# A change to a kernel

A Trainium2 kernel in raw Bass. Each change is traced through the code before it is run; then its result is given, and at the end why.

## The inputs

From the reference program:

~~~python
D_MODEL = 1024
BATCH = 1
SEQ = 512
DEPTH = 1
CHUNK = 64
N_META = 16
N_PAD = CHUNK - N_META
EPS = 1e-6
SSD_EXPAND = 2
SSD_D_INNER = SSD_EXPAND * D_MODEL
SSD_HEAD_DIM = 64
SSD_N_HEADS = SSD_D_INNER // SSD_HEAD_DIM
SSD_N_GROUPS = 8
SSD_HEADS_PER_GROUP = SSD_N_HEADS // SSD_N_GROUPS
SSD_D_STATE = 128
SSD_CONV_W = 4
SSD_CONV_DIM = SSD_D_INNER + 2 * SSD_N_GROUPS * SSD_D_STATE
SC_WIDTH = D_MODEL
SC_CONV_W = 3
N_BRANCH = 2
PEER_HEADS = 8
PEER_N_KEYS = 128
PEER_N_EXPERTS = PEER_N_KEYS * PEER_N_KEYS
PEER_D_KEY = 256
PEER_HALF = PEER_D_KEY // 2
PEER_TOPK = 16
PEER_BLOCK = CHUNK
PROJ_SIZES = (
    SSD_D_INNER,
    SSD_D_INNER,
    SSD_N_GROUPS * SSD_D_STATE,
    SSD_N_GROUPS * SSD_D_STATE,
    SSD_N_HEADS,
    SC_WIDTH,
    SC_WIDTH,
    SC_WIDTH,
    N_BRANCH * D_MODEL,
)
PROJ_TOTAL = sum(PROJ_SIZES)
N_HEADS_A = 8
N_KV_A = 2
HEAD_DIM_A = 64
WINDOW = 128
BLOCK = 128
N_HEADS_B = 8
QK_NOPE = 64
QK_ROPE = 32
V_DIM_B = 64
Q_LORA = 256
def setup_inputs(seed=0):
    out = dict(first_inputs(seed))
    for name, value in second_inputs(seed + 1).items():
        if name != "x":
            out[name + "_2"] = value
    return out
def setup_inputs(seed=0):
    import zlib
    import numpy as np
    out = dict(_drawn_inputs(seed))
    spreads = {}
    factors = {'ssd_conv_b': 3.0,
     'ssd_d': 3.41,
     'q_a_norm_2': 8.0,
     'kv_a_norm_2': 5.047,
     'post_norm_mix_2': 10.119,
     'pre_norm_mlp_2': 36.752,
     'post_norm_mlp_2': 52.94,
     'sinks_2': 7.207}
    for name, (base, spread) in spreads.items():
        noise = np.random.default_rng([zlib.crc32(name.encode()), seed]).standard_normal(out[name].shape)
        drawn = base * np.exp(spread * noise) if base else spread * noise
        out[name] = __import__('jax').numpy.asarray(drawn.astype(out[name].dtype))
    for name, factor in factors.items():
        out[name] = (out[name] * factor).astype(out[name].dtype)
    return out
~~~

## The kernel

This version passes the check below. Parts that the changes do not touch are left out, as marked.

~~~python
from collections import namedtuple
from contextlib import ExitStack
from itertools import accumulate
import concourse.bass as bass
import numpy as np
from concourse import mybir
F32 = mybir.dt.float32
BF16 = mybir.dt.bfloat16
I32 = mybir.dt.int32
U32 = mybir.dt.uint32
ALU = mybir.AluOpType
ACT = mybir.ActivationFunctionType
AX = mybir.AxisListType.X
ds = bass.ds
P = 128
D = 1024
KD = D // P
S = 512
NT = S // P
TT = 2
TOK = TT * P
META = 16
L = META + S
EPS = 1e-6
SLAB = 512
# ... lines 26 to 31 left out
HEADS, HDIM, GROUPS, STATE = 32, 64, 8, 128
HPG = HEADS // GROUPS
GW = HPG * HDIM
CONV_TAPS, SC_TAPS = 4, 3
# ... lines 36 to 45 left out
PH, NKEY, TOPK = 8, 128, 16
SLOTS = PH * TOPK
PAIR_ROWS = ((0, 1, 16, 0), (1, 4, 8, 16), (4, 8, 4, 40), (8, 16, 1, 56))
PAIRS = 64
HA, KVA, DA = 8, 2, 64
HB, NOPE, ROPE, VB = 8, 64, 32, 64
# ... lines 52 to 56 left out
SMALL_LOADS = 14
class Chain:
    def __init__(self, eng, sem):
        self.eng, self.sem, self.n = eng, sem, 0
    def mark(self, ins):
        ins.then_inc(self.sem, 1)
        self.n += 1
    def wait(self):
        self.eng.wait_ge(self.sem, self.n)
    def link(self, ins):
        self.mark(ins)
        self.wait()
# ... lines 69 to 72 left out
def _program(nc, t, out, top):
# ... lines 74 to 79 left out
    def sem(name, keep=False):
        s = nc.alloc_semaphore(unique(name))
        if not keep:
            in_stage.append(s)
        return s
# ... lines 85 to 94 left out
    def end_stage():
        stage[0] += 1
        for s in passed:
            nc.release_semaphore(s)
        passed[:] = in_stage
        in_stage.clear()
    def sbuf(ctx, name, shape, dt=F32):
        return ctx.enter_context(nc.sbuf_tensor(unique(name), shape, dt))
    def psum(ctx, name, shape, dt=F32):
        return ctx.enter_context(nc.psum_tensor(unique(name), shape, dt))
    small = Small(
        mix_gain=sbuf(top, "mix_gain", [P, KD]), mix2_gain=sbuf(top, "mix2_gain", [P, KD]),
        mlp_gain=sbuf(top, "mlp_gain", [P, KD]), ssd_gain=sbuf(top, "ssd_gain", [P, INNER // P]),
        sc_taps=sbuf(top, "sc_taps", [P, KD, SC_TAPS]), head_rows=sbuf(top, "head_rows", [P, 3, HEADS]),
        latent_gain=sbuf(top, "latent_gain", [P, 3]), sink=sbuf(top, "sink", [P, HA]),
        pos=sbuf(top, "pos", [P, NT], I32), freq=sbuf(top, "freq", [P, ROPE // 2]),
        count=sbuf(top, "count16", [P, TOPK]), far=sbuf(top, "far", [P, 2, P]))
    small_in, mix_gain_in = sem("small_in", keep=True), sem("mix_gain_in", keep=True)
    ident = sbuf(top, "ident", [P, P])
# ... lines 114 to 117 left out
    eps = sbuf(top, "eps", [P, 1])
# ... lines 119 to 147 left out
    frame = Frame(nc, t, sem, sbuf, psum, block, enter, leave, leave_sync)
    def norm_turn(tag, src, gain, dst, off, load=None, meta=None, row_gain_dram=None, keep=None, turn=True,
                  bg=None, ahead=(), constants=(), ready=None, room=None):
        n_tiles = src.shape[1]
        with ExitStack() as ctx:
            row_gain = sbuf(ctx, tag + "row_gain", [P, D]) if row_gain_dram is not None else None
            row_gain_in = sem(tag + "row_gain_in")
            if room is None:
                square = sbuf(ctx, tag + "square", [P, D])
                normed = keep if keep is not None else sbuf(ctx, tag + "normed", [P, n_tiles, D])
# ... lines 158 to 160 left out
            ss = sbuf(ctx, tag + "ss", [P, n_tiles + 1])
            root = sbuf(ctx, tag + "root", [P, n_tiles + 1])
            scale = sbuf(ctx, tag + "scale", [P, n_tiles + 1])
# ... lines 164 to 171 left out
            squared, scaled = sem(tag + "squared"), sem(tag + "scaled")
            turned_done, drained_act, drained_dve = (sem(tag + x) for x in ("turned", "drained_act", "drained_dve"))
# ... lines 174 to 196 left out
            def _(act):
# ... lines 198 to 200 left out
                for n, (x, _, i, rows) in enumerate(parts):
# ... lines 202 to 205 left out
                    act.activation(square[0:rows, :], x, ACT.Square,
                                   accum_out=ss[0:rows, i:i + 1]).then_inc(squared, 1)
                    act.wait_ge(squared, n + 1)
                    act.activation(root[0:rows, i:i + 1], ss[0:rows, i:i + 1], ACT.Sqrt, scale=1.0 / D,
                                   bias=eps[0:rows, :]).then_inc(root_ready, 1)
# ... lines 211 to 274 left out
    def first_slabs(tag, slots, weights):
        landed = [sem(f"{tag}_landed{i}", keep=True) for i in range(2)]
        return [(slots[i], weights[i], landed[i]) for i in range(2)]
# ... lines 278 to 304 left out
    experts = ExitStack()
    bg = Experts(nc, t, sem, experts, block, ident)
    chosen_ready = sem("chosen_ready", keep=True)
    first = ExitStack()
    with first:
# ... lines 310 to 329 left out
        def block_one(half, buffers, lend, bg, plans):
            M = 0 if half else META
            plans = iter(plans)
            def plan():
                if bg:
                    bg.plan(next(plans))
# ... lines 336 to 371 left out
            with ExitStack() as ctx:
                xT = uT[:, :, 0:TOK] if half else sbuf(ctx, "ffn_uT", [P, KD, TOK])
                slab = lend[4:6] or [sbuf(ctx, f"q_slab{i}", [P, KD, SLAB])[:] for i in range(2)]
                plan()
                keys, keys_in = sbuf(ctx, "keys", [P, 2 * PH, P]), sem("keys_in", keep=True)
                first = [(keys[:], t["peer_sub_keys"], keys_in)]
# ... lines 378 to 386 left out
        ring = bg.rows[:].rearrange("p r d -> p (r d)")
        spare = [ring[:, 0:2 * D].rearrange("p (m n) -> p m n", m=TT),
                 ring[:, 2 * D:2 * D + GROUPS * (META + TOK)].rearrange("p (g n) -> p g n", g=GROUPS),
                 ring[:, 5 * D:7 * D], ring[:, 7 * D:8 * D]] + [
                     ring[:, 8 * i * D // 2:8 * (i + 1) * D // 2].rearrange("p (k n) -> p k n", k=KD) for i in range(4)]
        block_one(0, [free[:, i * 512:(i + 1) * 512] for i in range(7)], spare, None, ())
        bg.start(0, u[0], part_h[0], chosen[0], weight[0], chosen_ready)
        block_one(1, [uT[:, i, 0:META + TOK - SC_TAPS + 1] for i in range(7)],
                  (part_h[1], tiles_of(u1[:])), bg, PLAN_ONE + (UNITS,))
        bg.start(1, u1, part_h[1], chosen1, weight1, chosen_ready)
# ... lines 397 to 403 stand in the diff
        with ExitStack() as ctx:
            gates2 = sbuf(ctx, "gates2", [P, 2 * KD, W])
            outs = sbuf(ctx, "attention_out", [P, (WA + HB * VB) // P, W])
            outA, outB = outs[:, 0:WA // P, :], outs[:, WA // P:, :]
            qaT = sbuf(ctx, "qaT", [P, WA // P, W])
            lora = sbuf(ctx, "lora", [P, T, LATENT - KVA * DA])
            kaT, latent, kbT, values = seen[half]
            kaT, kbT = (k[:, :, off * P:off * P + W] for k in (kaT, kbT))
# ... lines 412 to 434 stand in the diff
                latent_heads(frame, ident, eps, small, (small_in, 16 * SMALL_LOADS), lora, qbT, kbT, values, first, T, now)
                end_stage()
            slab = [sbuf(ctx, f"out2_slab{i}", [P, KD * SLAB]) for i in range(2)]
            landed = [sem(f"out2_landed{i}", keep=True) for i in range(2)]
            if now and first == 0:
                now.share_with_tensor(ctx, psum)
            plan()
# ... lines 442 to 444 left out
            end_stage()
            mixed2 = qbT[:].rearrange("p h n -> p (h n)").rearrange("p (m d) -> p m d", m=T)
            gain, gain_in = sbuf(ctx, "post_mix_gain", [P, D]), sem("post_mix_gain_in", keep=True)
            plan()
            merge_two(frame, slab, landed, outA, outB, gates2, mixed2, T, now,
                      [(gain[:], t["post_norm_mix_2"].partition_broadcast(P).rearrange("p a d -> p (a d)"), gain_in)])
            end_stage()
# ... lines 452 to 461 stand in the diff
            norm_turn("mlp_", x, small.mlp_gain, xT, 0, bg=now, ahead=first_two,
# ... lines 463 to 486 stand in the diff
    M = 0 if half else META
    W = M + TOK
    A = META + TOK if half else 0
    CONV = 4 * KD
    w_in = t["w_in"]
    with ExitStack() as ctx:
        slab = [sbuf(ctx, f"in_slab{i}", [P, KD, SLAB]) for i in range(2)]
        taps, bias, wdt = constants
# ... lines 495 to 497 left out
        bank = [psum(ctx, f"product{i}", [P, 512]) for i in range(4)]
        turned = [psum(ctx, f"x_turned{i}", [P, NT, P]) for i in range(2)]
# ... lines 500 to 502 left out
        landed = [sem(f"in_landed{i}") for i in range(2)]
# ... lines 504 to 525 left out
        def _(pe):
# ... lines 527 to 536 left out
            def z_tiles():
                for s in range(INNER // SLAB):
                    pe.wait_ge(landed[s % 2], 16 * (z_slab + s // 2 + 1))
                    for m in range(TT):
# ... lines 541 to 543 left out
                        at = A + M + m * P
# ... lines 545 to 568 left out
            for m in range(TT + (M > 0)):
                rows = P if m < TT else META
                at = A + M + m * P if m < TT else 0
# ... lines 572 to 580 left out
        def _(act):
# ... lines 582 to 585 left out
            def silu(n):
# ... lines 587 to 590 left out
                act.activation(dst, acc[n % 2], ACT.Silu, bias=bias[:, n:n + 1]).then_inc(act_done, 1)
# ... lines 592 to 657 left out
def scan(frame, consts, z, xs, xs_meta, bt, bt_meta, bf, cf, dt, state, rows, half, bg, gating=None):
    nc, t, sem, sbuf, psum, block, enter, leave, leave_sync = frame
    ident, identb, upper, ones, hidden, eps = consts
    M = 0 if half else META
    C = TT + (M > 0)
    N = GROUPS * TT
# ... lines 664 to 669 left out
    with ExitStack() as ctx:
# ... lines 671 to 684 left out
        square = sbuf(ctx, "y_square", [P, GW])
        ssq = sbuf(ctx, "y_ssq", [P, N])
        root = sbuf(ctx, "y_root", [P, N])
        scale = sbuf(ctx, "y_scale", [P, N])
# ... lines 689 to 710 left out
        squared, root_ready, scale_ready = sem("y_squared"), sem("y_root_ready"), sem("y_scale_ready")
# ... lines 712 to 952 left out
class Experts:
# ... lines 954 to 958 left out
    def __init__(self, nc, t, sem, ctx, block, ident):
        self.block, self.ident = block, ident
        self.tables = t["peer_u"][0], t["peer_v"][0]
        self.rows = ctx.enter_context(nc.sbuf_tensor("expert_rows", [P, self.RING, D], F32, side="right"))
        self.coef = ctx.enter_context(nc.sbuf_tensor("expert_coef", [P, TT, SLOTS], F32, side="right"))
        self.landed = [sem(f"rows_landed{i}", keep=True) for i in range(self.RING)]
        self.rows_used, self.gelu_ready, self.coef_ready, self.summed, self.complete, self.pe_used, self.diag_ready = (
            sem(x, keep=True) for x in ("rows_used", "gelu_ready", "coef_ready", "experts_summed", "experts_complete",
                                        "rows_used_by_pe", "diagonal_ready"))
# ... lines 968 to 976 left out
        section, at = divmod(r, SLOTS)
# ... lines 978 to 1002 left out
    def plan(self, n):
        self.base, self.goal = self.goal, min(self.goal + n, UNITS * len(self.halves))
# ... lines 1005 to 1080 left out
    def use_rest(self, dve):
        self.use(dve, self.goal - self.done)
def merge(frame, ident, uT, z, yT, gates, vT, h, small, half, bg):
    nc, t, sem, sbuf, psum, block, enter, leave, leave_sync = frame
    w_in = t["w_in"]
    KI = INNER // P
    W = SC_TAPS - 1 + TOK
# ... lines 1088 to 1090 left out
        slab = [sbuf(ctx, f"mix_slab{i}", [P, KD, SLAB]) for i in range(2)]
        gain, taps = small.ssd_gain, small.sc_taps
# ... lines 1093 to 1096 left out
        turned = [psum(ctx, f"y_turned{i}", [P, 2, TOK]) for i in range(4)]
        landed = [sem(f"mix_landed{i}") for i in range(2)]
        x_in = sem("x_again_in")
        product = sem("mix_product_done")
        turned_done, turned_used = sem("y_turned_done"), sem("y_turned_used")
        gates_used, sc_used, dve_used = sem("gates_used"), sem("sc_used"), sem("mix_dve_used")
        step = sem("mix_step")
# ... lines 1104 to 1283 left out
    nc, t, sem, sbuf, psum, block, enter, leave, leave_sync = frame
# ... lines 1285 to 1289 left out
        rest = sbuf(ctx, "score_rest", [P, TT, NKEY])
# ... lines 1291 to 1301 left out
        at = kept("best_at_float")
# ... lines 1303 to 1306 left out
        turned = [psum(ctx, f"keys_turned{i}", [P, 4, P]) for i in range(2)]
# ... lines 1308 to 1311 left out
        pos = kept("pairs_pos", U32).rearrange("p (h n) -> p h n", h=PH)
        bits = kept("pos_bits", U32).rearrange("p (a n) -> p a n", n=SLOTS)
        posf = kept("pos_float").rearrange("p (a n) -> p a n", n=SLOTS)
        part = kept("pos_parts").rearrange("p (a n) -> p a n", n=SLOTS)
        key_no = (room[:, 0:TOK] if bg else kept("key_no")).rearrange("p (k n) -> p k n", n=SLOTS)
        expsum = kept("route_expsum")
        product_done, turned_done, turned_used = sem("q_product_done"), sem("keys_turned_done"), sem("keys_turned_used")
        q_used, scores_done, scores_used, searched = (
            sem(x) for x in ("q_used", "scores_done", "scores_used", "searched"))
        step = sem("route_step")
# ... lines 1322 to 1505 left out
Q_LORA, KV_LORA = 256, 128
WA = HA * DA
LATENT = DA * KVA + Q_LORA + KV_LORA + ROPE
O2_QA = 2 * D
O2_KA = O2_QA + WA
O2_END = O2_KA + KVA * DA + LATENT
IN2_SLABS = (4, 0, 1, 2, 3)
def project_two(frame, xT, slab, landed, rest, rest_in, gates, qaT, kaT, latent, lora, T, bg):
    nc, t, sem, sbuf, psum, block, enter, leave, leave_sync = frame
    W = T * P
# ... lines 1516 to 1519 left out
        bank = [psum(ctx, f"in2_product{i}", [P, 512]) for i in range(4)]
        both = [b[:, 0:2 * W].rearrange("p (j n) -> p j n", j=2) for b in bank]
# ... lines 1522 to 1592 left out
    nc, t, sem, sbuf, psum, block, enter, leave, leave_sync = frame
# ... lines 1594 to 1604 left out
        gain, freq, pos_i = small.latent_gain, small.freq, small.pos[:, first:first + T]
        square = sbuf(ctx, "latent_square", [P, Q_LORA])
        ss = sbuf(ctx, "latent_ss", [P, T, 2])
        root = sbuf(ctx, "latent_root", [P, T, 2])
        scale = sbuf(ctx, "latent_scale", [P, T, 2])
        normed = sbuf(ctx, "latent_normed", [P, T, 3, P])
# ... lines 1611 to 1613 left out
        pos = sbuf(ctx, "pos", [P, T])
# ... lines 1615 to 1617 left out
        part = [sbuf(ctx, f"rope_part{i}", [P, T, HB, H2]) for i in range(4)]
        krot = sbuf(ctx, "k_rot", [P, T, ROPE])
        bank = [psum(ctx, f"lat_bank{i}", [P, 512]) for i in range(4)]
        lturn = [psum(ctx, f"lat_turned{i}", [P, NT, P]) for i in range(3)]
        w_in = sem("lat_w_in")
        squared, rooted, scaled, turned_done, latT_ready = (
            sem(x) for x in ("lat_squared", "lat_rooted", "lat_scaled", "lat_turned", "latT_ready"))
        product, q_ready, kv_ready, step = (sem(x) for x in ("lat_product", "q_tm_ready", "kv_tm_ready", "rope_step"))
# ... lines 1626 to 1772 left out
    nc, t, sem, sbuf, psum, block, enter, leave, leave_sync = frame
    T = x.shape[1]
    scaled_x = room[:, 0:T * D].rearrange("p (m d) -> p m d", m=T)
    normed = room[:, T * D:2 * T * D].rearrange("p (m d) -> p m d", m=T)
    with ExitStack() as ctx:
        ss, root, scale = (sbuf(ctx, "final_" + n, [P, T, 2]) for n in ("ss", "root", "scale"))
        bias = sbuf(ctx, "final_bias", [P, T])
        turned = [psum(ctx, f"mix2_turned{b}", [P, T, P]) for b in range(4)]
        row_gain_in, gained, squared, biased, rooted, step, done, turned_done, by_act, by_dve = (
            sem("final_" + n) for n in ("row_gain_in", "gained", "squared", "biased", "rooted", "step", "normed", "turned",
                                        "drained_act", "drained_dve"))
# ... lines 1784 to 1858 left out
def project_heads(frame, ident, eps, small, constants_in, xT, slab, landed, rest, rest_in, gates, qaT, kaT, latent, lora,
# ... lines 1860 to 1879 left out
    with ExitStack() as ctx:
        gain, freq, pos_i = small.latent_gain, small.freq, small.pos[:, first:first + 1]
        square = sbuf(ctx, "latent_square", [P, Q_LORA])
        ss, root, scale = (sbuf(ctx, "latent_" + n, [P, 2]) for n in ("ss", "root", "scale"))
        pos = sbuf(ctx, "pos", [P, 1])
# ... lines 1885 to 1887 left out
        bank = [psum(ctx, f"in2_product{i}", [P, 512]) for i in range(3)]
# ... lines 1889 to 1894 left out
        squared, rooted, scaled, turned_done, latT_ready = (
            sem("lat_" + n) for n in ("squared", "rooted", "scaled", "turned", "latT_ready"))
        head_done, q_ready, kv_ready, step = (sem(n) for n in ("lat_product", "q_tm_ready", "kv_tm_ready", "rope_step"))
# ... lines 1898 to 1911 left out
        def _(pe):
            enter(pe)
            def tiles(n, lhs):
# ... lines 1915 to 1967 left out
        def _(act):
# ... lines 1969 to 1975 left out
            for j in range(KVA):
                act.activation(twice[:, :, j, :].rearrange("p k (a d) -> p k a d", a=2),
                               rest[:, :, j * DA:(j + 1) * DA].unsqueeze(2).to_broadcast([P, KD, 2, DA]),
                               ACT.Copy).then_inc(twice_ready, 1)
# ... lines 1980 to 1982 left out
            act.activation(kaT, both[0], ACT.Copy).then_inc(drained, 1)
            act.wait_ge(product, QA)
            act.activation(lora[:, 0, 0:KR], bank[1][:, KVA * DA:], ACT.Copy)
            act.activation(latent[:, 0, :], bank[1][:, 0:KVA * DA], ACT.Copy).then_inc(drained, 1)
            act.wait_ge(drained, 2)
            for j, (a, w) in enumerate(((0, Q_LORA), (CKV, KV_LORA))):
                act.activation(square[:, 0:w], lora[:, 0, a:a + w], ACT.Square,
                               accum_out=ss[:, j:j + 1]).then_inc(squared, 1)
                act.wait_ge(squared, j + 1)
            for j, w in enumerate((Q_LORA, KV_LORA)):
                act.activation(root[:, j:j + 1], ss[:, j:j + 1], ACT.Sqrt, scale=1.0 / w, bias=eps[:]).then_inc(rooted, 1)
            for q in range(2):
                n = QA + q
                act.wait_ge(product, n + 1)
                act.activation(qaT[:, 2 * q:2 * q + 2, :], both[n % 3], ACT.Copy).then_inc(drained, 1)
# ... lines 1998 to 2001 left out
            act.wait_ge(turned_done, 1)
            for j in range(3):
                act.activation(latT[:, j, :], lturn[:, j, :], ACT.Copy, scale=gain[:, j:j + 1]).then_inc(latT_ready, 1)
            drain_gates(1)
            for side in range(2):
# ... lines 2007 to 2009 left out
                act.activation(values[:, 0, 4 * side:4 * side + 4, :], b[:, :, NOPE:], ACT.Copy).then_inc(kv_ready, 1)
            drain_gates(2)
            drain_gates(3)
            for n in range(0, 2 * HB, 2):
                act.wait_ge(head_turned, n + 1)
                act.activation(qbT[0:QB, n // 2, :], head_bank[n % 4][0:QB, 0:P], ACT.Copy).then_inc(head_used[0], 1)
# ... lines 2016 to 2019 left out
        def _(dve):
# ... lines 2021 to 2042 left out
            dve.wait_ge(rooted, 2)
# ... lines 2044 to 2046 left out
            dve.tensor_scalar(normed[:, 2, :], lora[:, 0, CKV:KR], scale[:, 1:2], None, ALU.mult).then_inc(scaled, 1)
# ... lines 2048 to 2050 left out
            def rotate(x, out, heads, parts, sem=None):
# ... lines 2052 to 2055 left out
                chain.wait()
# ... lines 2057 to 2064 left out
            chain.wait()
            dve.tensor_copy(k_tm[:, :, NOPE:], krot[:].unsqueeze(1).to_broadcast([P, HB, ROPE])).then_inc(kv_dve, 1)
            if bg:
                bg.use(dve, 6)
            for side in range(2):
                dve.wait_ge(head_done, side + 1)
                dve.tensor_copy(q_tm[:, 4 * side:4 * side + 4, :],
                                head_bank[side][:, 0:HB * QB // 2].rearrange("p (h d) -> p h d", d=QB)).then_inc(q_ready, 1)
# ... lines 2073 to 2076 left out
            for n in range(1, 2 * HB, 2):
                dve.wait_ge(head_turned, n + 1)
                dve.tensor_copy(kbT[0:QB, n // 2, :], head_bank[n % 4][0:QB, 0:P]).then_inc(head_used[1], 1)
            leave(dve)
            if bg:
                bg.use_rest(dve)
def attend(frame, consts, small, qaT, qbT, seen, outA, outB, first, T, bg, per, ahead):
# ... lines 2084 to 2091 stand in the diff
        return list(range(max(m - 1, 0), m + 1)) if kind == "A" else list(range(m + 1))
    with ExitStack() as ctx:
        pos_i, sink, far = small.pos[:, first:first + T], small.sink, small.far
        pos = sbuf(ctx, "pos2", [P, T])
        row_i = sbuf(ctx, "pos_row_i", [P, S], I32)
        row = sbuf(ctx, "pos_row", [P, S])
        dist = sbuf(ctx, "dist", [P, T, 2, P])
        neg = sbuf(ctx, "neg_dist", [P, T, 2, P])
        sink8 = sbuf(ctx, "sink_scaled", [P, HA])
# ... lines 2101 to 2110 left out
        row_in, step = sem("pos_row_in"), sem("att_step")
# ... lines 2112 to 2115 left out
        def _(sp):
            enter(sp)
            sp.dma_start(row_i[:], t["positions_2"].partition_broadcast(P).rearrange("p a n -> p (a n)")).then_inc(row_in, 16)
# ... lines 2119 to 2182 left out
        def _(act):
            enter(act)
            def exps(u):
# ... lines 2186 to 2195 left out
                act.activation(p_[u % 4][:, 0:n], src, ACT.Exp, bias=nb[:, u:u + 1], scale=scale,
                               accum_out=total[:, u:u + 1]).then_inc(exp_done, 1)
            def drain(u):
# ... lines 2199 to 2202 left out
                act.activation(pT[u % 2][:, 0:n], t_bank[u % 2][:, 0:n], ACT.Copy).then_inc(pt_ready, 1)
# ... lines 2204 to 2212 left out
                bg.diagonals(act, UNITS)
            leave(act)
            if bg:
                bg.activate(act)
        @block.vector
# ... lines 2218 to 2236 stand in the diff
                dve.wait_ge(s_done, u + 1)
                if kind == "A":
                    if u >= 2:
                        dve.wait_ge(exp_done, u - 1)
                    slope = 2.0 ** (-8.0 * (h + 1) / HA)
                    far = dist[:, m].rearrange("p k n -> p (k n)")[:, 2 * P - n:]
                    chain.mark(dve.tensor_copy(e[u % 2][:, n:n + 1], sink8[:, h:h + 1]))
# ... lines 2244 to 2246 left out
                    dve.tensor_scalar(nb[:, u:u + 1], top_[:, u:u + 1], -SA, None, ALU.mult).then_inc(stat, 1)
# ... lines 2248 to 2257 left out
            def out(u):
# ... lines 2259 to 2261 left out
                o = outA if kind == "A" else outB
                dve.tensor_copy(o[side, h // 2, m * P:(m + 1) * P], o_bank[u % 2][side, 0:P]).then_inc(out_done, 1)
            for u in range(N + 5):
                if u < N:
                    stats(u)
                if 0 <= u - 1 < N:
# ... lines 2268 to 2273 stand in the diff
            if bg:
                bg.use_rest(dve)
def merge_two(frame, slab, landed, outA, outB, gates, mixed, T, bg, ahead):
    nc, t, sem, sbuf, psum, block, enter, leave, leave_sync = frame
    KW = WA // P
    W = T * P
    with ExitStack() as ctx:
        slab = slab + [sbuf(ctx, "out2_slab2", [P, KD * SLAB])]
        bank = [psum(ctx, f"out2_product{i}", [P, 512]) for i in range(4)]
# ... lines 2283 to 2325 left out
        def _(dve):
            enter(dve)
            for n in range(KD):
# ... lines 2329 to 2332 left out
                else:
# ... lines 2334 to 2336 left out
                    dve.tensor_tensor(o, o, g, ALU.add).then_inc(drained, 1)
# ... lines 2338 to 2343 left out
        def _(act):
            enter(act)
            for n in range(KD, KD + 2 * T):
                act.wait_ge(product, n + 1)
                i, m = (n - KD) // T, (n - KD) % T
                act.activation(mixed[:, m, i * SLAB:(i + 1) * SLAB], bank[n % 4][:],
                               ACT.Copy).then_inc(drained, 1)
# ... lines 2351 to 2353 left out
def norm_add(frame, tag, src, gain, gain_in, h, eps, bg, out=None, ready=None):
    nc, t, sem, sbuf, psum, block, enter, leave, leave_sync = frame
    T = src.shape[1]
    with ExitStack() as ctx:
        square = sbuf(ctx, tag + "square", [P, D])
        term = [sbuf(ctx, f"{tag}term{i}", [P, D]) for i in range(2)]
        ss, root, scale = (sbuf(ctx, tag + x, [P, T]) for x in ("ss", "root", "scale"))
        squared, rooted, step, added, stored = (
            sem(tag + x) for x in ("squared", "rooted", "step", "added", "stored"))
        @block.sync
        def _(sp):
            enter(sp)
            if out is not None:
                for m in range(T):
                    sp.wait_ge(added, m + 1)
                    sp.dma_start(out[m * P:(m + 1) * P, :], h[:, m, :]).then_inc(stored, 16)
                sp.wait_ge(stored, 16 * T)
# ... lines 2371 to 2376 left out
        def _(act):
            enter(act)
            for m in range(T):
                act.activation(square[:], src[:, m, :], ACT.Square, accum_out=ss[:, m:m + 1]).then_inc(squared, 1)
                act.wait_ge(squared, m + 1)
                act.activation(root[:, m:m + 1], ss[:, m:m + 1], ACT.Sqrt, scale=1.0 / D, bias=eps[:]).then_inc(rooted, 1)
# ... lines 2383 to 2386 left out
        def _(dve):
            enter(dve)
            chain = Chain(dve, step)
            dve.wait_ge(gain_in, 16)
            for m in range(T):
                dve.wait_ge(rooted, m + 1)
                chain.link(dve.reciprocal(scale[:, m:m + 1], root[:, m:m + 1]))
                if m >= 2:
                    dve.wait_ge(added, m - 1)
                chain.link(dve.scalar_tensor_tensor(term[m % 2][:], src[:, m, :], scale[:, m:m + 1], gain[:],
                                                    ALU.mult, ALU.mult))
                dve.tensor_tensor(h[:, m, :], h[:, m, :], term[m % 2][:], ALU.add).then_inc(added, 1)
                if bg:
                    bg.use(dve, 3)
# ... lines 2401 to 2407 stand in the diff
    COUNT = FF // SLAB
    KF = FF // P
    W = T * P
    UPS = 2 if T > 2 else 4
    GELU_AT = 9
    order = [(False, 0)]
    for s in range(1, COUNT):
        order += [(False, s), (True, s - 1)]
    order += [(True, COUNT - 1)]
    R = len(slab)
    with ExitStack() as ctx:
        upT = sbuf(ctx, "upT", [P, 2 * PER, W])
        bank = [psum(ctx, f"mlp_up{i}", [P, 512]) for i in range(UPS)]
        down = [psum(ctx, f"mlp_down{i}", [P, 512]) for i in range(2 * T)]
# ... lines 2422 to 2427 stand in the diff
        def _(sp):
            enter(sp)
            for i in range(2, len(order)):
                if i >= R:
                    is_down, s = order[i - R]
# ... lines 2433 to 2435 left out
                        sp.wait_ge(up_done, PER * (s + 1))
                is_down, s = order[i]
                if is_down:
                    sp.dma_start(as_down(i % R), t["w_down_2"][s]).then_inc(landed[i % R], 16)
                else:
# ... lines 2441 to 2451 stand in the diff
                    if is_down:
                        pe.wait_ge(squared, n + 1)
                        for m in range(T):
                            for side in range(2):
                                ins = pe.matmul(down[2 * m + side][:], upT[:, n % (2 * PER), m * P:(m + 1) * P],
                                                as_down(i % R)[:, j, side * 512:(side + 1) * 512],
                                                start=n == 0, stop=n == KF - 1)
                        if j == PER - 1:
                            ins.then_inc(down_done, 1)
                    else:
                        if n >= UPS:
                            pe.wait_ge(relu_done, n - UPS + 1)
# ... lines 2464 to 2467 left out
            leave(pe)
        @block.scalar
        def _(act):
            enter(act)
# ... lines 2472 to 2477 stand in the diff
                act.wait_ge(up_done, n + 1)
# ... lines 2479 to 2484 stand in the diff
                    act.activation(y[:, m, side * 512:(side + 1) * 512], down[2 * m + side][:], ACT.Copy)
            leave(act)
# ... lines 2487 to 2495 stand in the diff
def column_slabs(w, starts, width):
    return np.stack([w[:, c:c + width].reshape(-1, P, width).transpose(1, 0, 2) for c in starts])
def laid_out(a):
    t = {name: a[name] for name in PLAIN}
# ... lines 2500 to 2530 left out
~~~

## The check

Each version is built for the chip and then run in the instruction-level simulator with its race detector on. The run must end, and the outputs must be finite and agree with the reference within bounds. A version can fail by a data race, a semaphore race, a deadlock, NaN or inf, wrong values, a read of memory that it has not written, or a refusal by the build. The simulator fills memory that was never written with NaN and refuses most reads of bytes that still belong to an earlier tile.

## Change 1, to the kernel above

~~~diff
--- before.py
+++ after.py
@@ -397,7 +397,7 @@
     def keys_and_values(ctx):
         return (sbuf(ctx, "kaT", [P, KVA, TOK]), sbuf(ctx, "latent", [P, TT, KVA * DA]),
                 sbuf(ctx, "kbT", [QB, HB, TOK]), sbuf(ctx, "values", [P, TT, HB, VB]))
-    def mix_two(first, T, seen, now, plan, per):
+    def mix_two(first, T, seen, now, plan, per, prepared=None):
         half, off = divmod(first, TT)
         W = T * P
         x = part_h[half][:, off:off + T, :]
@@ -412,23 +412,28 @@
             latent, values = latent[:, off:off + T, :], values[:, off:off + T, :, :]
             qbT = sbuf(ctx, "qbT", [P, HB, W]) if T == 1 else None
             with ExitStack() as part:
-                xT = sbuf(part, "xT", [P, KD, W])
-                slab = [sbuf(part, f"in2_slab{i}", [P, KD, SLAB]) for i in range(2)]
-                rest, rest_in = sbuf(part, "in2_rest", [P, KD, O2_END - O2_KA]), sem("in2_rest_in", keep=True)
-                first_two = first_slabs("in2", [s[:] for s in slab], [t["w_in_2"][i] for i in IN2_SLABS])
+                if prepared:
+                    weights = prepared
+                else:
+                    xT = sbuf(part, "xT", [P, KD, W])
+                    slab = [sbuf(part, f"in2_slab{i}", [P, KD, SLAB]) for i in range(2)]
+                    rest, rest_in = sbuf(part, "in2_rest", [P, KD, O2_END - O2_KA]), sem("in2_rest_in", keep=True)
+                    first_two = first_slabs("in2", [s[:] for s in slab], [t["w_in_2"][i] for i in IN2_SLABS])
+                    plan()
+                    norm_twice(frame, ident, eps, x, outs[:].rearrange("p a n -> p (a n)")[:, 0:D],
+                               gates2[:].rearrange("p a n -> p (a n)"), small.mix2_gain, (small_in, 16 * SMALL_LOADS), xT,
+                               now, [(rest[:], t["w_rest_2"][0], rest_in)] + first_two, (bg.complete, first + T))
+                    end_stage()
+                    weights = xT, slab, [f[2] for f in first_two], rest, rest_in
                 plan()
-                norm_twice(frame, ident, eps, x, outs[:].rearrange("p a n -> p (a n)")[:, 0:D],
-                           gates2[:].rearrange("p a n -> p (a n)"), small.mix2_gain, (small_in, 16 * SMALL_LOADS), xT, now,
-                           [(rest[:], t["w_rest_2"][0], rest_in)] + first_two, (bg.complete, first + T))
-                end_stage()
-                plan()
-                weights = xT, slab, [f[2] for f in first_two], rest, rest_in
                 if T > 1:
                     project_two(frame, *weights, gates2, qaT, kaT, latent, lora, T, now)
                 else:
                     project_heads(frame, ident, eps, small, (small_in, 16 * SMALL_LOADS), *weights, gates2, qaT, kaT,
                                   latent, lora, qbT, kbT, values, first, now)
                 end_stage()
+            if prepared:
+                experts.close()
             if T > 1:
                 qbT = sbuf(ctx, "qbT", [P, HB, W])
                 plan()
@@ -452,10 +457,14 @@
             plan()
             norm_add(frame, "post_mix_", mixed2, gain, gain_in, x, eps, now)
             end_stage()
-    def mlp_two(first, T, now, plan):
+    def mlp_two(first, T, now, plan, output=None, coming=None, adding=None):
         x = h[:, first:first + T, :]
         with ExitStack() as ctx:
-            xT = sbuf(ctx, "mlp_xT", [P, KD, T * P])
+            if output:
+                xT, gain, gain_in = output
+            else:
+                xT, gain, gain_in = (sbuf(ctx, "mlp_xT", [P, KD, T * P]), sbuf(ctx, "post_mlp_gain", [P, D]),
+                                     sem("post_mlp_gain_in", keep=True))
             slab = [sbuf(ctx, f"mlp_slab{i}", [P, KD, SLAB]) for i in range(3)]
             first_two = first_slabs("mlp", [s[:] for s in slab], t["w_up_2"])
             plan()
@@ -463,24 +472,35 @@
                       room=slab[2][:].rearrange("p k n -> p (k n)"))
             end_stage()
             y = xT[:].rearrange("p k n -> p (k n)").rearrange("p (m d) -> p m d", m=T)
-            gain, gain_in = sbuf(ctx, "post_mlp_gain", [P, D]), sem("post_mlp_gain_in", keep=True)
             plan()
             mlp(frame, xT, slab, [f[2] for f in first_two], y, T, now,
-                [(gain[:], t["post_norm_mlp_2"].partition_broadcast(P).rearrange("p a d -> p (a d)"), gain_in)])
+                [(gain[:], t["post_norm_mlp_2"].partition_broadcast(P).rearrange("p a d -> p (a d)"), gain_in)],
+                ident, eps, coming, adding)
             end_stage()
-            norm_add(frame, "post_mlp_", y, gain, gain_in, x, eps, None, out[0, first * P:(first + T) * P, :])
-            end_stage()
+            if not output:
+                norm_add(frame, "post_mlp_", y, gain, gain_in, x, eps, None, out[0, first * P:(first + T) * P, :])
+                end_stage()
     with ExitStack() as ctx:
         plans = iter(PLAN_TWO + (2 * UNITS,))
         plan = lambda: bg.plan(next(plans))
+        LAST = TT + 1
         seen = [keys_and_values(ctx)]
         with experts:
             mix_two(0, TT, seen, bg, plan, 3)
             seen.append(keys_and_values(ctx))
             mix_two(TT, 1, seen, bg, plan, 2)
-            mlp_two(0, TT + 1, bg, plan)
-        mix_two(TT + 1, 1, seen, None, lambda: None, 0)
-        mlp_two(TT + 1, 1, None, lambda: None)
+            output = (sbuf(ctx, "mlp_xT", [P, KD, LAST * P]), sbuf(ctx, "post_mlp_gain", [P, D]),
+                      sem("post_mlp_gain_in", keep=True))
+            xT, slab0, slab1, rest = (ring[:, a:b] for a, b in ((0, D), (D, 5 * D), (5 * D, 9 * D),
+                                                                (9 * D, 9 * D + KD * (O2_END - O2_KA))))
+            by_depth = lambda x: x.rearrange("p (k n) -> p k n", k=KD)
+            prepared = (by_depth(xT), [by_depth(slab0), by_depth(slab1)], [sem(f"in2_landed{i}", keep=True) for i in range(2)],
+                        by_depth(rest), sem("in2_rest_in", keep=True))
+            mlp_two(0, LAST, bg, plan, output, Coming(h[:, LAST, :], slab1, small.mix2_gain, *prepared))
+            mix_two(LAST, 1, seen, None, lambda: None, 0, prepared)
+        tiles = output[0][:].rearrange("p k n -> p (k n)").rearrange("p (m d) -> p m d", m=LAST)
+        mlp_two(LAST, 1, None, lambda: None, adding=(tiles, *output[1:], h, out))
+Coming = namedtuple("Coming", "x room gain xT slab landed rest rest_in")
 def project(frame, slab_loader, ident, uT, z, xs, xs_meta, bt, bt_meta, bf, cf, dt, constants, carry,
             buffers, half, bg, constants_in, choice_exp=None, choice_made=None):
     nc, t, sem, sbuf, psum, block, enter, leave, leave_sync = frame
@@ -2084,8 +2104,8 @@
     nc, t, sem, sbuf, psum, block, enter, leave, leave_sync = frame
     ident, identb, hidden = consts
     SA, SB = DA ** -0.5, QB ** -0.5
-    units = [("A", m, h) for m in range(T) for h in range(HA)] + [("B", m, h) for m in range(T) for h in range(HB)]
-    N = len(units)
+    units = [("B", m, h) for m in range(T) for h in range(HB)] + [("A", m, h) for m in range(T) for h in range(HA)]
+    N, DISTANCES_AT = len(units), 3
     def blocks(u):
         kind, m, _ = units[u]
         m += first
@@ -2218,19 +2238,20 @@
         def _(dve):
             enter(dve)
             chain = Chain(dve, step)
-            dve.wait_ge(row_in, 16)
-            chain.mark(dve.tensor_scalar(sink8[:], sink[:], 1.0 / SA, None, ALU.mult))
-            chain.mark(dve.tensor_copy(pos[:], pos_i))
-            chain.mark(dve.tensor_copy(row[:], row_i[:]))
-            chain.wait()
-            for m in range(T):
-                for k in range(2):
-                    at = max(first + m - 1 + k, 0)
-                    chain.mark(dve.tensor_scalar(neg[:, m, k, :], row[:, at * P:(at + 1) * P], pos[:, m:m + 1], None,
-                                                 ALU.subtract))
-            chain.wait()
-            chain.link(dve.scalar_tensor_tensor(dist[:], neg[:], -1.0, neg[:], ALU.mult, ALU.max))
-            chain.link(dve.tensor_tensor(dist[:], dist[:], far[:].unsqueeze(1).to_broadcast([P, T, 2, P]), ALU.max))
+            def distances():
+                dve.wait_ge(row_in, 16)
+                chain.mark(dve.tensor_scalar(sink8[:], sink[:], 1.0 / SA, None, ALU.mult))
+                chain.mark(dve.tensor_copy(pos[:], pos_i))
+                chain.mark(dve.tensor_copy(row[:], row_i[:]))
+                chain.wait()
+                for m in range(T):
+                    for k in range(2):
+                        at = max(first + m - 1 + k, 0)
+                        chain.mark(dve.tensor_scalar(neg[:, m, k, :], row[:, at * P:(at + 1) * P], pos[:, m:m + 1], None,
+                                                     ALU.subtract))
+                chain.wait()
+                chain.link(dve.scalar_tensor_tensor(dist[:], neg[:], -1.0, neg[:], ALU.mult, ALU.max))
+                chain.link(dve.tensor_tensor(dist[:], dist[:], far[:].unsqueeze(1).to_broadcast([P, T, 2, P]), ALU.max))
             def stats(u):
                 kind, m, h = units[u]
                 n = len(blocks(u)) * P
@@ -2268,6 +2289,8 @@
                     norm(u - 1)
                 if 0 <= u - 5 < N:
                     out(u - 5)
+                if u == DISTANCES_AT:
+                    distances()
                 if bg:
                     bg.use(dve, per)
             leave(dve)
@@ -2401,7 +2424,7 @@
             leave(dve)
             if bg:
                 bg.use_rest(dve)
-def mlp(frame, xT, slab, landed, y, T, bg, ahead):
+def mlp(frame, xT, slab, landed, y, T, bg, ahead, ident, eps, coming, adding):
     nc, t, sem, sbuf, psum, block, enter, leave, leave_sync = frame
     FF = 4 * D
     PER = SLAB // P
@@ -2422,6 +2445,22 @@
         landed = landed + [sem("mlp_landed2")]
         up_done, relu_done, squared, down_done = (
             sem(x) for x in ("up_done", "up_relu_done", "up_squared", "down_done"))
+        row_gain_in, gained, next_squared, biased, rooted, normed_done, turned_done, turned_used, step = (
+            sem("next_" + x) for x in ("row_gain_in", "gained", "squared", "biased", "rooted", "normed", "turned",
+                                       "turned_used", "step"))
+        added_squared, added_rooted, added, stored = (
+            sem("post_mlp_" + x) for x in ("squared", "rooted", "added", "stored"))
+        if coming:
+            row_gain, scaled_x, normed = (coming.room[:, i * D:(i + 1) * D] for i in range(3))
+            ss, root, scale = (sbuf(ctx, "next_" + x, [P, 2]) for x in ("ss", "root", "scale"))
+            bias = sbuf(ctx, "next_bias", [P, 1])
+        if adding:
+            others, others_gain, others_gain_in, residual, out = adding
+            OTHERS = others.shape[1]
+            square = sbuf(ctx, "post_mlp_square", [P, D])
+            term = [sbuf(ctx, f"post_mlp_term{i}", [P, D]) for i in range(2)]
+            others_ss, others_root, others_scale = (sbuf(ctx, "post_mlp_" + x, [P, OTHERS]) for x in ("ss", "root", "scale"))
+            SQUARES_AT, ROOTS_AT = 10, 14
         def as_down(i):
             return slab[i][:].rearrange("p k n -> p (k n)").rearrange("p (k n) -> p k n", k=PER)
         @block.sync
@@ -2441,11 +2480,31 @@
                     sp.dma_start(slab[i % R][:], t["w_up_2"][s]).then_inc(landed[i % R], 16)
             for dst, src, in_ in ahead:
                 sp.dma_start(dst, src).then_inc(in_, 16)
+            if coming:
+                sp.wait_ge(bg.complete, NT)
+                sp.dma_start(row_gain, t["ln_final"].rearrange("(a d) -> a d", a=1).partition_broadcast(P).rearrange(
+                    "p a d -> p (a d)")).then_inc(row_gain_in, 16)
+                sp.dma_start(coming.rest, t["w_rest_2"][0]).then_inc(coming.rest_in, 16)
+                sp.dma_start(coming.slab[0], t["w_in_2"][IN2_SLABS[0]]).then_inc(coming.landed[0], 16)
+                sp.wait_ge(turned_done, KD)
+                sp.wait_ge(gained, 2)
+                sp.dma_start(coming.slab[1], t["w_in_2"][IN2_SLABS[1]]).then_inc(coming.landed[1], 16)
+            if adding:
+                for m in range(OTHERS):
+                    sp.wait_ge(added, m + 1)
+                    sp.dma_start(out[0, m * P:(m + 1) * P, :], residual[:, m, :]).then_inc(stored, 16)
+                sp.wait_ge(stored, 16 * OTHERS)
             leave_sync(sp)
         @block.tensor
         def _(pe):
             enter(pe)
             for i, (is_down, s) in enumerate(order):
+                if coming and i == len(order) - 1:
+                    pe.wait_ge(normed_done, 1)
+                    pe.wait_ge(relu_done, KF)
+                    for d in range(KD):
+                        pe.transpose(bank[d // 4][:, d % 4 * P:(d % 4 + 1) * P], normed[:, d * P:(d + 1) * P], ident[:]
+                                     ).then_inc(turned_done, 1)
                 pe.wait_ge(landed[i % R], 16 * (i // R + 1))
                 for j in range(PER):
                     n = s * PER + j
@@ -2472,6 +2531,15 @@
             for n in range(KF):
                 if bg and n == GELU_AT:
                     bg.activate(act)
+                if adding and 0 <= n - SQUARES_AT < OTHERS:
+                    m = n - SQUARES_AT
+                    if m:
+                        act.wait_ge(added_squared, m)
+                    act.activation(square[:], others[:, m, :], ACT.Square, accum_out=others_ss[:, m:m + 1]
+                                   ).then_inc(added_squared, 1)
+                if adding and n == ROOTS_AT:
+                    act.wait_ge(added_squared, OTHERS)
+                    act.activation(others_root[:], others_ss[:], ACT.Sqrt, scale=1.0 / D, bias=eps[:]).then_inc(added_rooted, 1)
                 if n >= 2 * PER and n % PER == 0:
                     act.wait_ge(down_done, n // PER - 1)
                 o = upT[:, n % (2 * PER), :]
@@ -2479,6 +2547,20 @@
                 act.activation(o, bank[n % UPS][:, 0:W], ACT.Relu).then_inc(relu_done, 1)
                 act.wait_ge(relu_done, n + 1)
                 act.activation(o, o, ACT.Square).then_inc(squared, 1)
+            if coming:
+                act.wait_ge(bg.complete, NT)
+                act.activation(normed, coming.x, ACT.Square, accum_out=ss[:, 0:1]).then_inc(next_squared, 1)
+                act.wait_ge(next_squared, 1)
+                act.wait_ge(gained, 1)
+                act.activation(normed, scaled_x, ACT.Square, accum_out=ss[:, 1:2]).then_inc(next_squared, 1)
+                act.wait_ge(next_squared, 2)
+                act.activation(root[:, 0:1], ss[:, 0:1], ACT.Sqrt, scale=1.0 / D, bias=eps[:]).then_inc(rooted, 1)
+                act.wait_ge(biased, 1)
+                act.activation(root[:, 1:2], ss[:, 1:2], ACT.Sqrt, scale=1.0 / D, bias=bias[:]).then_inc(rooted, 1)
+                for d in range(KD):
+                    act.wait_ge(turned_done, d + 1)
+                    act.activation(coming.xT[:, d, :], bank[d // 4][:, d % 4 * P:(d % 4 + 1) * P], ACT.Copy,
+                                   scale=coming.gain[:, d:d + 1]).then_inc(turned_used, 1)
             act.wait_ge(down_done, COUNT)
             for m in range(T):
                 for side in range(2):
@@ -2487,9 +2569,30 @@
         @block.vector
         def _(dve):
             enter(dve)
+            chain = Chain(dve, step)
+            if coming:
+                bg.use_rest(dve)
+                dve.wait_ge(bg.complete, NT)
+                dve.wait_ge(row_gain_in, 16)
+                dve.tensor_tensor(scaled_x, coming.x, row_gain, ALU.mult).then_inc(gained, 1)
+                dve.wait_ge(next_squared, 1)
+                chain.link(dve.tensor_scalar(bias[:], ss[:, 0:1], 1.0 / D, EPS, ALU.mult, ALU.add))
+                dve.tensor_scalar(bias[:], bias[:], EPS, None, ALU.mult).then_inc(biased, 1)
+                dve.wait_ge(rooted, 2)
+                chain.link(dve.reciprocal(scale[:], root[:]))
+                dve.tensor_scalar(normed, scaled_x, scale[:, 1:2], None, ALU.mult).then_inc(normed_done, 1)
+                dve.tensor_scalar(coming.x, scaled_x, scale[:, 0:1], None, ALU.mult).then_inc(gained, 1)
+            if adding:
+                dve.wait_ge(others_gain_in, 16)
+                dve.wait_ge(added_rooted, 1)
+                chain.link(dve.reciprocal(others_scale[:], others_root[:]))
+                for m in range(OTHERS):
+                    if m >= 2:
+                        dve.wait_ge(added, m - 1)
+                    chain.link(dve.scalar_tensor_tensor(term[m % 2][:], others[:, m, :], others_scale[:, m:m + 1],
+                                                        others_gain[:], ALU.mult, ALU.mult))
+                    dve.tensor_tensor(residual[:, m, :], residual[:, m, :], term[m % 2][:], ALU.add).then_inc(added, 1)
             leave(dve)
-            if bg:
-                bg.use_rest(dve)
 PLAIN = ("x", "meta_tokens", "ssd_dt_bias", "ssd_a_log", "ssd_d", "ln_ffn", "peer_u", "peer_v", "ln_final", "w_kv_b_2",
          "sinks_2", "post_norm_mix_2", "post_norm_mlp_2")
 COLUMNS = ("ln_mix", "ssd_norm", "ssd_conv_b", "pre_norm_mix_2", "pre_norm_mlp_2", "q_a_norm_2", "kv_a_norm_2")
~~~

### Trace

1. Hunks in order.
 - `mix_two` gains `prepared`. With it, `norm_twice` and its stage are skipped, `weights = prepared`, and `experts.close()` follows the projection stage.
 - `mlp_two` gains `output`, `coming` and `adding`. `xT`, `gain` and `gain_in` may come from outside, and `norm_add` is skipped when `output` is given.
 - The driver carves `xT`, `slab0`, `slab1` and `rest` out of `ring`, and runs the last `mix_two` inside `with experts`.
 - `attend` puts B units before A units and moves the distance setup into `distances()`, called at `u == 3`.
 - `mlp` gets new semaphores and buffers, extra SP DMAs, eight PE transposes into `bank[0]` and `bank[1]`, and Act and DVE work for the next tile's double norm (`coming`) or the earlier tiles' final add (`adding`). `bg.use_rest` moves ahead of `leave(dve)`.

2. `attend`: is `dist` written before its first reader? With T=1 the A units start at u=8, with T=2 at u=16. `distances()` runs after `stats(3)`, and its last two writes use `chain.link`, which waits. `stats(8)` therefore reads finished `dist` and `sink8`. The local `far` in `stats` belongs to that function only, so `distances` sees the outer `small.far`. At u=8 the wait is `exp_done >= 7`, and earlier B units provide those increments. The output is chosen by `kind`, so the order does not matter there. Closed by `chain.link(dve.tensor_tensor(dist[:]...`.

3. Ring carving: sizes. `O2_END - O2_KA` = 128 + 544 = 672, and 8*672 = 5376 elements = 5.25 D. The last piece ends at 14.25 D. `spare` already slices the ring up to 16 D, so the bounds hold. `slab1` is 5D to 9D; `room` uses 5D-6D for `row_gain`, 6D-7D for `scaled_x`, 7D-8D for `normed`. `xT` at 0-D, `slab0` at D-5D and `rest` from 9D are disjoint from those.

4. Can the ring still be in use by the experts? SP, Act and DVE each wait `bg.complete` at NT=4 before touching it: SP before the `row_gain` DMA, Act before the first Square, DVE after `bg.use_rest(dve)`. PE touches `normed` only after `normed_done`. Where `complete` is incremented is left out; the removed path used `(bg.complete, first + T)` = 4 as its readiness for this same tile of data, which shows the meaning for `h` but not for every ring reader. No fault is visible in the printed lines.

5. `slab1` reuse: the DMA of `coming.slab[1]` overwrites `row_gain`, `scaled_x` and `normed`. It waits `turned_done >= 8`, so PE has finished reading `normed`, and `gained >= 2`, which is attached to the final read of `scaled_x`. `row_gain` was read by the instruction that made `gained` 1. This is ordered.

6. Norm arithmetic. DVE makes `scaled_x = x*g`; Act makes ss0 = sum x², ss1 = sum (xg)². `bias` = (ss0/D + EPS)*EPS, and root1 = sqrt(ss1/D + bias). This equals the double norm with both epsilons folded, so `normed = scaled_x / root1` is right, and `coming.x = scaled_x / root0` is the first norm. Semaphores: Act waits `next_squared` 1, then `gained` 1, then after the second Square `next_squared` 2; DVE waits `next_squared` 1 before `bias`, and `rooted` 2 before the reciprocal. Act waits `biased` before reading `bias`. Every DVE read-after-write has a link or a wait.

7. Is there a cycle of waits? `order` has 16 entries; at i=15 (down 7) PE waits `normed_done` and `relu_done >= 32`. By then up 7 (i=13) and down 6 (i=14) are issued. Act at n=28 waits `down_done >= 6`, which down 5 (i=12) supplies, so all 32 Relus finish. DVE needs `row_gain_in`, which SP issues after its loop; SP's last trip concerns slab i-R = 12, also supplied. Act then reaches `turned_done`. No cycle appears.

8. The transposes themselves. For T=3, `UPS = 2`, so `bank` has two PSUM tensors of [128, 512] fp32, each one full 2 KiB bank; `down` takes the other six. PE writes `bank[d // 4][:, d % 4 * P:...]`: d=0,1,2,3 go to bank 0 at columns 0, 128, 256, 384, and d=4..7 to bank 1. The wait `pe.wait_ge(relu_done, KF)` closes the earlier Relu reads, once, before d=0.

9. Who orders PE against Act among these eight? PE's loop has no wait inside: each transpose only does `.then_inc(turned_done, 1)`. Act does `act.wait_ge(turned_done, d + 1)` and then reads `bank[d // 4]`. First trip: when `turned_done` is 1, Act starts reading bank 0, columns 0-127, all 128 partitions, while PE is free to write d=1, 2 and 3 into bank 0. The bytes differ, but the bank and all four quadrants are the same.

10. Does anything hold one back? Act's queue reaches `turned_done` early, because its preceding work (both roots) completes before DVE can even produce `normed`. PE's transposes are queued back to back. `turned_used` is incremented by Act but no printed engine waits on it. Middle trip d=4: PE writes bank 1 while Act may read bank 0, which is harmless, but d=5..7 repeats the conflict in bank 1. The Trainium skill's PSUM page says a TensorE write and a ScalarE read in one bank and quadrant at once collide even at disjoint columns, and are not arbitrated. In `project_heads`, by contrast, three transposes share `lturn` and the reads follow one `turned_done` wait at 1, and `head_turned` uses one bank per transpose.

11. `adding` in the last `mlp`. OTHERS=3: Squares at n=10, 11, 12 with waits 1 and 2 between, root at n=14 after `added_squared >= 3`. DVE m=2 waits `added >= 1` before reusing `term[0]`. `residual[:, m]` covers tiles 0-2 while this stage's own tile is 3. SP stores after `added >= m+1`, and waits `stored` 48. `others` is `output[0]`, allocated in the outer context and filled by the earlier `mlp`. Sound.

12. `prepared` consumption: `landed[0]`, `landed[1]` and `rest_in` are fresh kept semaphores, each raised by 16, as `first_slabs` did. `experts.close()` comes after `end_stage()`; the second exit finds an empty stack. The new SBUF totals cannot be formed from the printed lines.

13. Weighing. Data flow, values and wait cycles hold as printed. The fault is step 9: unordered PE writes and Act reads in banks 0 and 1, possible from the first trip and likely on any schedule where both engines run. It would be met as a PSUM bank conflict before any output is compared. The remaining doubt is whether the detector compares whole banks or bytes only; the hidden ring readers of step 4 are a smaller one, of the same kind.

Verdict before the run: it fails with a data race (chance of passing: 24 in 100).

### Result

The version failed with a data race.

~~~text
PsumBankConflict: PSUM bank conflict (core 0): Activation READ(mlp_up0_723) and the earlier PE WRITE(mlp_up0_723) both use PSUM bank 0, partitions 0-31, and nothing orders them: the earlier instruction is PE instruction #4389 and engine Activation is only synchronized with PE instructions through #4386.
Prior Instruction I-17990 :  PE Matmult out=[dt.float32@mlp_up0_723_set+384:[[512, 128], [1, 128]]] in=[dt.float32@ident_16_set:[[128, 128], [1, 128]], dt.float32@expert_rows_set+7552:[[16384, 128], [1, 128]]] start_tensor_calc=True stop_tensor_calc=True is_transpose=True tile_size=(128, 128) tile_position=(0, 0)  update:S[next_turned_742]++1
Current Instruction I-18174 : ACT Activation wait:S[next_turned_742]>=1 out=[dt.float32@expert_rows_set:[[16384, 128], [1, 128]]] in=[dt.float32@mlp_up0_723_set:[[512, 128], [1, 128]], 0, dt.float32@mix2_gain_3_set:[[8, 128], [1, 1]], 0] func=ActivationFunctionType.Copy  update:S[next_turned_used_743]++1
~~~

## Trying a fix

Step 9 found it: on `mlp_up0`, bank 0, Act's first read waits only for `next_turned` 1, which covers PE through #4386. PE write #4389, at column 384, is d=3. Each read must wait for its bank's fourth transpose: count 4, then 8 for `bank[1]`.

~~~diff
--- before.py
+++ after.py
@@ -2559,5 +2559,5 @@
                 act.activation(root[:, 1:2], ss[:, 1:2], ACT.Sqrt, scale=1.0 / D, bias=bias[:]).then_inc(rooted, 1)
                 for d in range(KD):
-                    act.wait_ge(turned_done, d + 1)
+                    act.wait_ge(turned_done, 4 * (d // 4 + 1))
                     act.activation(coming.xT[:, d, :], bank[d // 4][:, d % 4 * P:(d % 4 + 1) * P], ACT.Copy,
                                    scale=coming.gain[:, d:d + 1]).then_inc(turned_used, 1)
~~~

Count 4 orders all writes of `bank[0]` before its reads, and count 8 does so for `bank[1]`. Writing one bank while Act reads the other is allowed, and the later down matmuls use other banks. PE waits for none of these Act reads, so no cycle arises, and no space is added. The risk is a second fault in the prepared projection or the `adding` stage, which had not yet run; their printed waits look complete. Chance of passing: 84 in 100.

The patched version passed the check.

The run confirms that whole-bank waits remove the conflict and that the prepared projection and `adding` stages raise no fault in the simulator; the patched version was not run on a chip. The patch cures the fault. It gives up only the overlap of Act's reads with PE's writes in one bank, which is the overlap that is not allowed. The other hunks ran only together, so none is proven alone. No further place to mend shows in the printed lines.

## Why change 1 failed

The deciding rule is the checker's, and it goes by bank and partitions, not by bytes: a read by one engine and a write by another need an order even at disjoint columns. Before the change, `mlp` put one up tile in each of these banks; Act waited `up_done` for that tile, and PE waited `relu_done` before reusing the bank.

A chip would be harmed where the two overlap in time: the Trainium skill's PSUM page reports a hardware error and mostly wrong read data.

The trace in hindsight. Steps 9 and 10 decided it, and they hold.

The result settles step 13's doubt about the detector. Step 4's ring readers and step 10's comparison with `project_heads` rest in part on left-out lines. The patched version keeps the ring code and passes, so the simulator finds no fault there.

To carry over. When two engines access the same PSUM bank in the same 32-partition quadrant, check that every such pair of accesses is ordered, one way or the other, even where the columns differ. When several TensorE writes are packed into such a bank and another engine drains them, either a drain waits for the later writes too, or those writes wait for the drain.
